# A change to a kernel

A Trainium2 kernel in Tile for eight cores. Each change is traced through the code before it is run; then its result is given, and at the end why.

## The inputs

From the reference program:

~~~python
D_MODEL = 1024
BATCH = 1
SEQ = 1024
DEPTH = 2
N_MIXERS = 2
N_META = 16
N_HEADS = 8
HEAD_DIM = D_MODEL // (2 * N_HEADS)
V_DIM = 2 * HEAD_DIM
CONV_WIDTH = 3
CONV_GROUPS = 8
D_FF = 4 * D_MODEL
Q_BLOCK = 128
RMS_EPS = 1e-6
N_ATTN_LAYERS = (DEPTH + 1) // 2
N_CONV_LAYERS = DEPTH // 2
kernel_name = 'hybrid_diffattn_shortconv_sqrelu_trunk'
_drawn_inputs = setup_float32
def setup_float32(seed: int = 0) -> dict:
    key = jax.random.key(0)
    ks = jax.random.split(key, 10)
    x = jax.random.normal(ks[0], (BATCH, SEQ, D_MODEL), jnp.float32)
    meta_tokens = jax.random.normal(ks[1], (N_META, D_MODEL), jnp.float32)
    norm_g = 1.0 + 0.05 * jax.random.normal(ks[2], (DEPTH, 4, D_MODEL), jnp.float32)
    w_in = jax.random.normal(ks[3], (DEPTH, D_MODEL, 3 * D_MODEL), jnp.float32) * D_MODEL ** -0.5
    w_out = jax.random.normal(ks[4], (DEPTH, D_MODEL, D_MODEL), jnp.float32) * D_MODEL ** -0.5
    lambda_params = 0.1 * jax.random.normal(ks[5], (N_ATTN_LAYERS, 4, HEAD_DIM), jnp.float32)
    subln_g = 1.0 + 0.05 * jax.random.normal(ks[6], (N_ATTN_LAYERS, V_DIM), jnp.float32)
    conv_w = jax.random.normal(ks[7], (N_CONV_LAYERS, CONV_WIDTH, D_MODEL), jnp.float32) * CONV_WIDTH ** -0.5
    w_up = jax.random.normal(ks[8], (DEPTH, D_MODEL, D_FF), jnp.float32) * D_MODEL ** -0.5
    w_down = jax.random.normal(ks[9], (DEPTH, D_FF, D_MODEL), jnp.float32) * D_FF ** -0.5
    return {'x': x, 'meta_tokens': meta_tokens, 'norm_g': norm_g, 'w_in': w_in, 'w_out': w_out,
            'lambda_params': lambda_params, 'subln_g': subln_g, 'conv_w': conv_w,
            'w_up': w_up, 'w_down': w_down}
def setup_float32(seed=0):
    import zlib
    import numpy as np
    out = dict(_drawn_inputs(seed))
    spreads = {}
    factors = {}
    for name, (base, spread) in spreads.items():
        noise = np.random.default_rng([zlib.crc32(name.encode()), seed]).standard_normal(out[name].shape)
        drawn = base * np.exp(spread * noise) if base else spread * noise
        out[name] = __import__('jax').numpy.asarray(drawn.astype(out[name].dtype))
    for name, factor in factors.items():
        out[name] = (out[name] * factor).astype(out[name].dtype)
    return out
def setup_inputs():
    return {k: jnp.asarray(v).astype(jnp.bfloat16) for k, v in setup_float32(0).items()}
~~~

## The kernel

This version passes the check below.

~~~python
import ml_dtypes
import numpy as np
import concourse.bass as bass
from concourse import mybir
F32 = mybir.dt.float32
BF = mybir.dt.bfloat16
ALU = mybir.AluOpType
ACTF = mybir.ActivationFunctionType
AX = mybir.AxisListType.X
GROUPS = [list(range(8))]
L = 1040
D = 1024
NB = 128
EPS = 1e-6
LAM0 = 0.8 - 0.6
T = 130
def input_shard_spec():
    return {}
def _consts():
    bf = ml_dtypes.bfloat16
    i = np.arange(128)
    ident = np.eye(128, dtype=np.float32)
    mq = np.where(i[None, :] > i[:, None], -1e30, 0.0)
    mt = mq.T
    ones = np.full((128, 128), 1.0 / D)
    cst = np.stack([ident, mq, mt, ones], axis=1).astype(bf)
    pos = np.arange(L)
    hi, lo = (pos // 8) * 8, pos % 8
    kb = np.zeros((8, 33, L), np.float32)
    qb = np.zeros((8, 33, L), np.float32)
    for h in range(8):
        s = 2.0 ** -(h + 1)
        kb[h, 0], kb[h, 1], kb[h, 2], kb[h, 3], kb[h, 32] = s * hi, s * lo, 1, 1, 1
        qb[h, 0], qb[h, 1], qb[h, 2], qb[h, 3] = 1, 1, -s * hi, -s * lo
    sel = np.zeros((8, 16, 2), np.float32)
    for r in range(8):
        sel[r, 2 * r, 0] = sel[r, 2 * r + 1, 1] = 1
    return cst, kb.astype(bf), qb.astype(bf), sel.astype(bf)
def kernel(tc, ins, outs):
    nc = tc.nc
    V, A, G, PE, SP = nc.vector, nc.scalar, nc.gpsimd, nc.tensor, nc.sync
    x = ins["x"][0]
    meta, norm_g, w_in, w_out = ins["meta_tokens"], ins["norm_g"], ins["w_in"], ins["w_out"]
    w_up, w_down = ins["w_up"], ins["w_down"]
    out = outs[0][0]
    cst_np, kb_np, qb_np, sel_np = _consts()
    cst_d = nc.inline_tensor(cst_np, name="cst")
    kb_d = nc.inline_tensor(kb_np, name="kbias")
    qb_d = nc.inline_tensor(qb_np, name="qbias")
    sel_d = nc.inline_tensor(sel_np, name="selh")
    pid = SP.partition_id()
    def mm(o, lhsT, rhs, start, stop):
        return PE.matmul(o, lhsT, rhs, start=start, stop=stop, skip_group_check=True)
    A.preload_act_table_set("natural_log_exp_and_others")
    def rsqrt(o, i, scale=1.0, bias=0.0):
        A.activation(o, i, ACTF.Ln, bias=bias, scale=scale)
        A.activation(o, o, ACTF.Exp, scale=-0.5)
    pers = tc.sbuf_pool(name="pers", bufs=1)
    wpool = tc.sbuf_pool(name="wpool", bufs=10)
    with pers as sb, wpool as wp:
        specs = []
        def add(src):
            specs.append(src)
            return len(specs) - 1
        c_out0 = [add(w_out[0, kh * 512:(kh + 1) * 512, :].rearrange("(k p) d -> p k d", p=128)) for kh in range(2)]
        c_mlp = [[], []]
        def add_mlp(l):
            for c in range(8):
                u = add(w_up[l, :, c * 512:(c + 1) * 512].rearrange("(k p) f -> p k f", p=128))
                d = add(w_down[l, c * 512:(c + 1) * 512, :].rearrange("(k p) d -> p k d", p=128))
                c_mlp[l].append((u, d))
        add_mlp(0)
        c_in1 = []
        for half in range(2):
            c_in1.append([add(w_in[1, :, j * 1024 + half * 512: j * 1024 + half * 512 + 512].rearrange("(k p) f -> p k f", p=128)) for j in range(3)])
        c_out1 = [add(w_out[1, kh * 512:(kh + 1) * 512, :].rearrange("(k p) d -> p k d", p=128)) for kh in range(2)]
        add_mlp(1)
        NBUF = 10
        wtiles = {}
        def load(i):
            if i >= len(specs):
                return
            src = specs[i]
            t = wp.tile([128, src.shape[1], src.shape[2]], BF, name="wchunk")
            SP.dma_start(out=t[:], in_=src)
            wtiles[i] = t
        def done(i):
            load(i + NBUF)
        cst = sb.tile([128, 4, 128], BF, name="cst_sb")
        A.dma_start(out=cst[:], in_=cst_d[:])
        ident, mq, mt, ones = cst[:, 0, :], cst[:, 1, :], cst[:, 2, :], cst[:, 3, :]
        gv = sb.tile([128, 128], BF, name="gv")
        A.dma_start(out=gv[0:64, :], in_=norm_g.rearrange("l n (k p) -> (l n k) p", p=128))
        A.dma_start(out=gv[64:88, :], in_=ins["conv_w"].rearrange("l w (k p) -> (l w k) p", p=128))
        A.dma_start(out=gv[88:89, :], in_=ins["subln_g"][:, :])
        lamv = sb.tile([128, 4, 64], BF, name="lamv")
        A.dma_start(out=lamv[:], in_=ins["lambda_params"].rearrange("l a b -> l (a b)").to_broadcast([128, 256]).rearrange("p (a b) -> p a b", a=4))
        gfin = sb.tile([128, 1024], BF, name="gfin")
        gT = sb.tile([128, 89], F32, name="gT")
        hres = sb.tile([128, 8, T], F32, name="hres")
        osrc = sb.tile([128, 8, T], BF, name="osrc")
        odst = sb.tile([128, 8, T], BF, name="odst")
        nlam = sb.tile([128, 1], F32, name="nlam")
        epst = sb.tile([128, 1], F32, name="epst")
        V.memset(epst[:], EPS)
        def gcol(l, n, k):
            i = (l * 4 + n) * 8 + k
            return gT[:, i:i + 1]
        def gblk(l, n, k0, k1, t):
            i = (l * 4 + n) * 8
            return gT[:, i + k0:i + k1].unsqueeze(2).to_broadcast([128, k1 - k0, t])
        with tc.sbuf_pool(name="pre", bufs=1) as pre, tc.sbuf_pool(name="pre2", bufs=2) as pre2, \
                tc.psum_pool(name="psS", bufs=2) as psS, tc.psum_pool(name="psT", bufs=2) as psT, \
                tc.psum_pool(name="psA", bufs=1) as psA:
            xt = pre.tile([128, 9, D], BF, name="xt")
            SP.dma_start(out=xt[0:16, 0, :], in_=meta[:, :])
            SP.dma_start(out=xt[16:128, 0, :], in_=x[0:112, :])
            SP.dma_start(out=xt[:, 1, :], in_=x[112:240, :])
            wqkv = pre.tile([128, 8, 3, 128], BF, name="wqkv")
            for j in range(3):
                SP.dma_start(out=wqkv[:, :, j, :], in_=w_in[0, :, bass.ds(pid * 128 + j * 1024, 128)].rearrange("(k p) c -> p k c", p=128))
            for b in range(2, 8, 2):
                SP.dma_start(out=xt[:, b:b + 2, :], in_=x[128 * b - 16:128 * b + 240, :].rearrange("(a p) d -> p a d", p=128))
            SP.dma_start(out=xt[0:16, 8, :], in_=x[1008:1024, :])
            qa = pre.tile([128, 2, L], BF, name="qa")
            ka = pre.tile([128, 2, L], BF, name="ka")
            for c in range(2):
                SP.dma_start(out=qa[64:97, c, :], in_=qb_d[bass.ds(pid, 1), :, :].rearrange("o r l -> (o r) l"))
                SP.dma_start(out=ka[64:97, c, :], in_=kb_d[bass.ds(pid, 1), :, :].rearrange("o r l -> (o r) l"))
            xo = pre.tile([128, D], BF, name="xo")
            xh = pre.tile([16, D], BF, name="xh")
            sel = pre.tile([16, 2], BF, name="sel")
            SP.dma_start(out=xo[:], in_=x[bass.ds(pid * 128, 128), :])
            A.dma_start(out=xh[0:2, :], in_=meta[14:16, :])
            for r in range(1, 8):
                A.dma_start(out=xh[2 * r:2 * r + 2, :], in_=x[128 * r - 2:128 * r, :])
            SP.dma_start(out=sel[:], in_=sel_d[bass.ds(pid, 1), :, :].rearrange("o r l -> (o r) l"))
            A.dma_start(out=gfin[:], in_=norm_g[1, 3:4, :].to_broadcast([128, 1024]))
            for i in range(NBUF):
                load(i)
            lt = pre.tile([128, 2, 64], F32, name="lt")
            ls = pre.tile([128, 2], F32, name="ls")
            V.tensor_tensor(lt[:], lamv[:, 0:4:2, :], lamv[:, 1:4:2, :], ALU.mult)
            V.reduce_sum(ls[:], lt[:], axis=AX)
            A.activation(ls[:], ls[:], ACTF.Exp)
            V.tensor_tensor(nlam[:], ls[:, 0:1], ls[:, 1:2], ALU.subtract)
            V.tensor_scalar(nlam[:], nlam[:], LAM0, None, ALU.add)
            pt = psA.tile([128, 128], BF, name="t1")
            PE.transpose(pt[:, 0:89], gv[0:89, :], ident[0:89, 0:89])
            V.tensor_copy(gT[:], pt[:, 0:89])
            for k in range(8):
                V.tensor_scalar(wqkv[:, k, :, :], wqkv[:, k, :, :], gcol(0, 0, k), None, ALU.mult)
            hT = pre.tile([128, 8, L], BF, name="hT")
            v1 = pre.tile([128, 9, 130], BF, name="v1")
            V.memset(v1[:, :, 128:129], 1.0)
            def qk(lo, hi):
                for j, dst, scale in ((0, qa, 0.125), (1, ka, 1.0)):
                    p = psT.tile([128, 512], F32, name="st")
                    for k in range(8):
                        mm(p[:, 0:hi - lo], wqkv[:, k, j, :], hT[:, k, lo:hi], k == 0, k == 7)
                    A.activation(dst[0:64, 0, lo:hi], p[0:64, 0:hi - lo], ACTF.Copy, scale=scale)
                    V.tensor_scalar(dst[0:64, 1, lo:hi], p[64:128, 0:hi - lo], scale, None, ALU.mult)
            for b in range(9):
                n = 128 if b < 8 else 16
                ss = pre2.tile([128, 1], F32, name="ss")
                junk = pre2.tile([128, D], BF, name="junk")
                if b % 3 != 2:
                    A.activation(junk[0:n, :], xt[0:n, b, :], ACTF.Square, accum_out=ss[0:n, :])
                else:
                    V.scalar_tensor_tensor(junk[0:n, :], xt[0:n, b, :], 1.0, xt[0:n, b, :], ALU.mult, ALU.mult, accum_out=ss[0:n, :])
                rsqrt(ss[0:n, :], ss[0:n, :], scale=1.0 / D, bias=epst[0:n, :])
                xn = pre2.tile([128, D], BF, name="xn")
                V.tensor_scalar(xn[0:n, :], xt[0:n, b, :], ss[0:n, :], None, ALU.mult)
                tp = psS.tile([128, 8, 128], BF, name="s")
                for k in range(8):
                    PE.transpose(tp[:, k, 0:n], xn[0:n, k * 128:(k + 1) * 128], ident[0:n, 0:n])
                if b % 2:
                    V.tensor_copy(hT[:, :, 128 * b:128 * b + n], tp[:, :, 0:n])
                else:
                    A.activation(hT[:, :, 128 * b:128 * b + n], tp[:, :, 0:n], ACTF.Copy)
                if b == 3:
                    qk(0, 512)
                if b == 7:
                    qk(512, 1024)
                if b == 8:
                    qk(1024, 1040)
                vp = psT.tile([128, 512], F32, name="st")
                for k in range(8):
                    mm(vp[0:n, 0:128], hT[:, k, 128 * b:128 * b + n], wqkv[:, k, 2, :], k == 0, k == 7)
                V.tensor_copy(v1[0:n, b, 0:128], vp[0:n, 0:128])
            for k in range(8):
                pr = psA.tile([128, T], F32, name="t1")
                mm(pr[:, 2:T], xo[:, k * 128:(k + 1) * 128], ident, True, True)
                mm(pr[:, 0:2], xh[:, k * 128:(k + 1) * 128], sel[:], True, True)
                V.tensor_copy(hres[:, k, :], pr[:])
            def maxpass(b):
                n = 128 if b < 8 else 16
                q0 = 128 * b
                nm = pre2.tile([128, 2], BF, name="nm")
                nk = min(q0 + n, 1024)
                if b == 8:
                    nmx = pre2.tile([128, 2, 2], F32, name="nmx")
                    dg = psA.tile([16, 2, 16], F32, name="t1")
                for c in range(2):
                    s = psS.tile([128, 1024], F32, name="s")
                    for k0 in range(0, nk, 512):
                        k1 = min(k0 + 512, nk)
                        dgl = b < 8 and k1 == nk
                        mm(s[0:n, k0:k1], qa[0:68, c, q0:q0 + n], ka[0:68, c, k0:k1], True, not dgl)
                        if dgl:
                            mm(s[0:n, q0:k1], ident, mq, False, True)
                    if b < 8:
                        V.tensor_reduce(nm[:, c:c + 1], s[:, 0:nk], AX, ALU.max, negate=True)
                    else:
                        mm(dg[:, c, :], qa[0:68, c, q0:q0 + n], ka[0:68, c, q0:q0 + n], True, False)
                        mm(dg[:, c, :], ident[0:16, 0:16], mq[0:16, 0:16], False, True)
                        V.tensor_reduce(nmx[0:n, c, 0:1], s[0:n, 0:nk], AX, ALU.max, negate=True)
                        V.tensor_reduce(nmx[0:n, c, 1:2], dg[:, c, :], AX, ALU.max, negate=True)
                        V.tensor_tensor(nm[0:n, c:c + 1], nmx[0:n, c, 0:1], nmx[0:n, c, 1:2], ALU.min)
                r = psA.tile([128, 2, 128], F32, name="t1")
                for c in range(2):
                    mm(r[:, c, 0:n], nm[0:n, c:c + 1].to_broadcast([n, 128]), ident[0:n, 0:n], True, True)
                V.tensor_copy(qa[96:97, :, q0:q0 + n], r[96:97, :, 0:n])
            def softmax(b):
                q0 = 128 * b
                if b < 8:
                    p = pre2.tile([128, 16, 128], BF, name="pT")
                    for j0 in range(0, b + 1, 2):
                        j1 = min(j0 + 2, b + 1)
                        st = psT.tile([128, 4, 128], F32, name="st")
                        for j in range(j0, j1):
                            for c in range(2):
                                o = st[:, (j - j0) * 2 + c, :]
                                mm(o, ka[0:97, c, 128 * j:128 * j + 128], qa[0:97, c, q0:q0 + 128], True, j < b)
                                if j == b:
                                    mm(o, ident, mt, False, True)
                        A.activation(p[:, 2 * j0:2 * j1, :], st[:, 0:2 * (j1 - j0), :], ACTF.Exp)
                    return p
                p = pre2.tile([128, 18, 16], BF, name="pT8")
                st = psT.tile([128, 18, 16], F32, name="st")
                for j in range(8):
                    for c in range(2):
                        mm(st[:, 2 * j + c, :], ka[0:97, c, 128 * j:128 * j + 128], qa[0:97, c, q0:q0 + 16], True, True)
                for c in range(2):
                    mm(st[0:16, 16 + c, :], ka[0:97, c, 1024:1040], qa[0:97, c, q0:q0 + 16], True, False)
                    mm(st[0:16, 16 + c, :], ident[0:16, 0:16], mt[0:16, 0:16], False, True)
                A.activation(p[:, 0:16, :], st[:, 0:16, :], ACTF.Exp)
                A.activation(p[0:16, 16:18, :], st[0:16, 16:18, :], ACTF.Exp)
                return p
            def av(b, p):
                n = 128 if b < 8 else 16
                o = psA.tile([128, 2, 129], F32, name="av")
                for c in range(2):
                    for j in range(b + 1):
                        kk = 128 if j < 8 else 16
                        mm(o[0:n, c, :], p[0:kk, 2 * j + c, 0:n], v1[0:kk, j, 0:129], j == 0, j == b)
                r = pre2.tile([128, 2], F32, name="r")
                V.reciprocal(r[0:n, :].unsqueeze(2), o[0:n, :, 128:129])
                V.tensor_tensor(r[0:n, 1:2], r[0:n, 1:2], nlam[0:n, :], ALU.mult)
                t = pre2.tile([128, 128], F32, name="t")
                A.activation(t[0:n, :], o[0:n, 1, 0:128], ACTF.Copy, scale=r[0:n, 1:2])
                ob = pre2.tile([128, 128], F32, name="ob")
                V.scalar_tensor_tensor(ob[0:n, :], o[0:n, 0, 0:128], r[0:n, 0:1], t[0:n, :], ALU.mult, ALU.subtract)
                os_ = pre2.tile([128, 1], F32, name="os")
                A.activation(t[0:n, :], ob[0:n, :], ACTF.Square, accum_out=os_[0:n, :])
                rsqrt(os_[0:n, :], os_[0:n, :], scale=1.0 / 128, bias=epst[0:n, :])
                on = pre2.tile([128, 128], BF, name="on")
                V.tensor_scalar(on[0:n, :], ob[0:n, :], os_[0:n, :], 1.0 - LAM0, ALU.mult, ALU.mult)
                tp = psA.tile([128, 128], BF, name="t1")
                PE.transpose(tp[:, 0:n], on[0:n, :], ident[0:n, 0:n])
                if b < 8:
                    V.tensor_scalar(osrc[:, b, 0:114], tp[:, 14:128], gT[:, 88:89], None, ALU.mult)
                if b > 0:
                    V.tensor_scalar(osrc[:, b - 1, 114:130], tp[:, 0:16], gT[:, 88:89], None, ALU.mult)
            order = [0, 1, 2, 3, 4, 8, 5, 6, 7]
            maxpass(order[0])
            prev = None
            for i, b in enumerate(order):
                if i + 1 < 9:
                    maxpass(order[i + 1])
                p = softmax(b)
                if prev is not None:
                    av(*prev)
                prev = (b, p)
            av(*prev)
        with tc.collective(replica_groups=GROUPS, shared_outs=[odst[:]], sems=1) as cc:
            (recv,) = cc.sems
            inc = cc.remote_dma_broadcast_einops(odst[:], osrc[:], remote_sem=recv, rearrange="R p S f -> S p R f")
            cc.wait_inc(recv, inc, acquire=[odst[:]])
        with tc.sbuf_pool(name="post", bufs=1) as po, tc.sbuf_pool(name="post2", bufs=3) as po2, \
                tc.psum_pool(name="psAcc", bufs=1) as psAcc, tc.psum_pool(name="psU", bufs=3) as psU, \
                tc.psum_pool(name="psM", bufs=1) as psM:
            def accs():
                return [psAcc.tile([128, 3 if i < 2 else 2, T], F32, name=f"acc{i}") for i in range(3)]
            def acc(ts, d, n):
                return ts[d // 3][:, d % 3, 0:n]
            def meansq(src, n, name):
                ms = psM.tile([128, T], F32, name="ms")
                sq = po.tile([128, 8, T], BF, name="sq")
                for i in range(3):
                    k0, k1 = 3 * i, min(3 * i + 3, 8)
                    A.activation(sq[:, k0:k1, 0:n], src(i), ACTF.Square)
                    for k in range(k0, k1):
                        mm(ms[:, 0:n], ones, sq[:, k, 0:n], k == 0, k == 7)
                return ms
            def boundary(ts, n, l, ng, l2, ng2, e2, hold, hnew, hb):
                gg = po2.tile([128, 8], F32, name="gg")
                i1, i2 = (l * 4 + ng) * 8, (l2 * 4 + ng2) * 8
                V.tensor_tensor(gg[:], gT[:, i1:i1 + 8], gT[:, i2:i2 + 8], ALU.mult)
                hg = po.tile([128, 8, T], F32, name="hg")
                G.tensor_tensor(hg[:, :, 0:n], hold, gblk(l2, ng2, 0, 8, n), ALU.mult)
                ms = meansq(lambda i: ts[i][:, 0:(3 if i < 2 else 2), 0:n], n, "ms")
                mgg = po.tile([128, 8, T], F32, name="mgg")
                mg = po.tile([128, 8, T], F32, name="mg")
                for i in range(3):
                    k0, k1 = 3 * i, min(3 * i + 3, 8)
                    V.tensor_tensor(mgg[:, k0:k1, 0:n], ts[i][:, 0:k1 - k0, 0:n], gg[:, k0:k1].unsqueeze(2).to_broadcast([128, k1 - k0, n]), ALU.mult)
                rstd = po.tile([128, T], F32, name="rstd")
                if e2 is None:
                    rsqrt(rstd[:, 0:n], ms[:, 0:n], bias=epst[:])
                else:
                    V.tensor_tensor(rstd[:, 0:n], ms[:, 0:n], e2[:, 0:n], ALU.add)
                    rsqrt(rstd[:, 0:n], rstd[:, 0:n])
                rb = lambda a, b: rstd[:, 0:n].unsqueeze(1).to_broadcast([128, b - a, n])
                for k0, k1 in ((0, 2), (2, 5), (5, 8)):
                    V.tensor_tensor(mgg[:, k0:k1, 0:n], mgg[:, k0:k1, 0:n], rb(k0, k1), ALU.mult)
                    V.tensor_tensor(hb[:, k0:k1, 0:n], mgg[:, k0:k1, 0:n], hg[:, k0:k1, 0:n], ALU.add)
                for i in range(3):
                    k0, k1 = 3 * i, min(3 * i + 3, 8)
                    V.tensor_tensor(mg[:, k0:k1, 0:n], ts[i][:, 0:k1 - k0, 0:n], gblk(l, ng, k0, k1, n), ALU.mult)
                G.tensor_tensor(mg[:, :, 0:n], mg[:, :, 0:n], rb(0, 8), ALU.mult)
                G.tensor_tensor(hnew, mg[:, :, 0:n], hold, ALU.add)
            def mlp_e2(h, n):
                ms = meansq(lambda i: h[:, 3 * i:min(3 * i + 3, 8), 0:n], n, "m2")
                e2 = po.tile([128, T], F32, name="e2")
                V.tensor_scalar(e2[:, 0:n], ms[:, 0:n], EPS, None, ALU.add)
                V.scalar_tensor_tensor(e2[:, 0:n], e2[:, 0:n], EPS, e2[:, 0:n], ALU.mult, ALU.mult)
                return e2
            def mlp(l, n, hb, down):
                pend = None
                for c in range(8):
                    iu, idn = c_mlp[l][c]
                    for f in range(4):
                        u = psU.tile([128, T], F32, name="u")
                        for k in range(8):
                            mm(u[:, 0:n], wtiles[iu][:, k, f * 128:(f + 1) * 128], hb[:, k, 0:n], k == 0, k == 7)
                        a2 = po2.tile([128, T], BF, name="a2")
                        ru = po2.tile([128, T], F32, name="ru")
                        A.activation(ru[:, 0:n], u[:, 0:n], ACTF.Relu)
                        V.tensor_tensor(a2[:, 0:n], ru[:, 0:n], ru[:, 0:n], ALU.mult)
                        if pend is not None:
                            down(*pend)
                            if pend[1] == 3:
                                done(pend[3])
                        pend = (c, f, a2, idn)
                    done(iu)
                down(*pend)
                done(pend[3])
            ts = accs()
            for h in range(8):
                w = wtiles[c_out0[h // 4]]
                for d in range(8):
                    mm(acc(ts, d, T), w[:, h % 4, d * 128:(d + 1) * 128], odst[:, h, :], h == 0 and d % 3 == 0, h == 7)
                if h % 4 == 3:
                    done(c_out0[h // 4])
            h1 = po.tile([128, 8, T], F32, name="h1")
            hb = po.tile([128, 8, T], BF, name="hb")
            boundary(ts, T, 0, 1, 0, 2, None, hres[:], h1[:], hb)
            e2 = mlp_e2(h1, T)
            ts0 = accs()
            def down0(c, f, a2, idn):
                for d in range(8):
                    mm(acc(ts0, d, T), wtiles[idn][:, f, d * 128:(d + 1) * 128], a2[:], c == 0 and f == 0 and d % 3 == 0, c == 7 and f == 3)
            mlp(0, T, hb, down0)
            h2 = po.tile([128, 8, T], F32, name="h2")
            hb1 = po.tile([128, 8, T], BF, name="hb")
            boundary(ts0, T, 0, 3, 1, 0, e2, h1[:], h2[:], hb1)
            ms = meansq(lambda i: h2[:, 3 * i:min(3 * i + 3, 8), :], T, "m3")
            rs = po.tile([128, T], F32, name="rs")
            rs2 = po.tile([128, T], F32, name="rs2")
            rsqrt(rs[:], ms[:], bias=epst[:])
            V.tensor_tensor(rs2[:], rs[:], rs[:], ALU.mult)
            N1 = 128
            gy = po.tile([128, 8, N1], BF, name="gy")
            ts1 = accs()
            for i in range(8):
                half, f = i // 4, i % 4
                ps = []
                for j in range(3):
                    u = psU.tile([128, T], F32, name="u")
                    w = wtiles[c_in1[half][j]]
                    for k in range(8):
                        mm(u[:], w[:, k, f * 128:(f + 1) * 128], hb1[:, k, :], k == 0, k == 7)
                    ps.append(u)
                cu = po2.tile([128, T], F32, name="cu")
                A.activation(cu[:], ps[1][:], ACTF.Copy)
                V.tensor_tensor(cu[:], cu[:], ps[2][:], ALU.mult)
                V.tensor_tensor(cu[:], cu[:], rs2[:], ALU.mult)
                y = po2.tile([128, N1], F32, name="y")
                cw = lambda j: gT[:, 64 + j * 8 + i:64 + j * 8 + i + 1]
                V.tensor_scalar(y[:], cu[:, 2:T], cw(2), None, ALU.mult)
                V.scalar_tensor_tensor(y[:], cu[:, 1:T - 1], cw(1), y[:], ALU.mult, ALU.add)
                V.scalar_tensor_tensor(y[:], cu[:, 0:T - 2], cw(0), y[:], ALU.mult, ALU.add)
                bg = po2.tile([128, N1], F32, name="bg")
                V.tensor_tensor(bg[:], ps[0][:, 2:T], rs[:, 2:T], ALU.mult)
                G.tensor_tensor(gy[:, i, :], bg[:], y[:], ALU.mult)
                if f == 3:
                    for j in range(3):
                        done(c_in1[half][j])
            for k in range(8):
                w = wtiles[c_out1[k // 4]]
                for d in range(8):
                    mm(acc(ts1, d, N1), w[:, k % 4, d * 128:(d + 1) * 128], gy[:, k, :], k == 0 and d % 3 == 0, k == 7)
                if k % 4 == 3:
                    done(c_out1[k // 4])
            h3 = po.tile([128, 8, T], F32, name="h3")
            hb2 = po.tile([128, 8, T], BF, name="hb")
            boundary(ts1, N1, 1, 1, 1, 2, None, h2[:, :, 2:T], h3[:, :, 0:N1], hb2)
            h3b = po.tile([128, 8, N1], BF, name="h3b")
            G.tensor_copy(h3b[:], h3[:, :, 0:N1])
            hp = psM.tile([128, 8, 128], BF, name="hp")
            for k in range(8):
                PE.transpose(hp[:, k, :], h3b[:, k, :], ident)
            ht = po.tile([128, D], F32, name="ht")
            A.activation(ht[:].rearrange("p (k c) -> p k c", k=8), hp[:], ACTF.Copy)
            jk = po.tile([128, D], BF, name="jk")
            et = po.tile([128, 1], F32, name="et")
            A.activation(jk[:], ht[:], ACTF.Square, accum_out=et[:])
            V.tensor_scalar(et[:], et[:], 1.0 / D, EPS, ALU.mult, ALU.add)
            V.scalar_tensor_tensor(et[:], et[:], EPS, et[:], ALU.mult, ALU.mult)
            ya = [psAcc.tile([128, 512], F32, name=f"acc{i}") for i in range(2)]
            def down1(c, f, a2, idn):
                for hh in range(2):
                    mm(ya[hh][:], a2[:, 0:N1], wtiles[idn][:, f, hh * 512:(hh + 1) * 512], c == 0 and f == 0, c == 7 and f == 3)
            mlp(1, N1, hb2, down1)
            yg = po.tile([128, D], F32, name="yg")
            ob = po.tile([128, D], BF, name="ob")
            sy = po.tile([128, 2], F32, name="sy")
            for hh in range(2):
                sl = slice(hh * 512, hh * 512 + 512)
                A.activation(jk[:, sl], ya[hh][:], ACTF.Square, accum_out=sy[:, hh:hh + 1])
                V.tensor_tensor(yg[:, sl], ya[hh][:], gfin[:, sl], ALU.mult)
            rt = po.tile([128, 1], F32, name="rt")
            V.tensor_tensor(rt[:], sy[:, 0:1], sy[:, 1:2], ALU.add)
            V.tensor_scalar(rt[:], rt[:], 1.0 / D, et[:], ALU.mult, ALU.add)
            rsqrt(rt[:], rt[:])
            V.scalar_tensor_tensor(ob[:], yg[:], rt[:], ht[:], ALU.mult, ALU.add)
            every = po.tile([128, 8, D], BF, name="every")
            with tc.collective(replica_groups=GROUPS, shared_outs=[every[:]], sems=1) as cc:
                (recv,) = cc.sems
                inc = cc.remote_dma_broadcast_einops(every[:], ob[:], remote_sem=recv, repeat="R p f -> S p R f")
                cc.wait_inc(recv, inc, acquire=[every[:]])
            SP.dma_start(out=out.rearrange("(r p) d -> p r d", p=128), in_=every[:])
~~~

## The check

Each version is built for the chip and then run in the instruction-level simulator with its race detector on. The run must end, and the outputs must be finite and agree with the reference within bounds. A version can fail by a data race, a semaphore race, a deadlock, NaN or inf, wrong values, a read of memory that it has not written, or a refusal by the build. The simulator fills memory that was never written with NaN and refuses most reads of bytes that still belong to an earlier tile. Tile gives a tile its slot at its first write; tiles of one tag take their slots in the order in which the code first writes them, while other ready work may be reordered; a deadlock over slots is found when the kernel is built. The race detector takes semaphore waits and drains, with what follows from them, as order. Queue order serves between TensorE's matmuls and transposes, except in the row-tile case below; on another engine it does not order a compute instruction's write after an earlier compute instruction's read, whatever the distance. It also counts as data races, when nothing orders them, two engines on one PSUM bank and 32-partition quadrant, reads included; two matmuls from different row tiles of one tiling mode into one bank and quadrant; and two Pool instructions in which different Q7 cores both read or both write the same 16 partitions, the cores being counted from each operand's start partition. A wait on an engine's compute instruction covers its earlier compute instructions. Most reads of SBUF or PSUM bytes last written under another tensor's name are refused, padding included.

## Change 1, to the kernel above

~~~diff
--- before.py
+++ after.py
@@ -23,7 +23,8 @@
     mq = np.where(i[None, :] > i[:, None], -1e30, 0.0)
     mt = mq.T
     ones = np.full((128, 128), 1.0 / D)
-    cst = np.stack([ident, mq, mt, ones], axis=1).astype(bf)
+    m0 = np.where(i[:, None] >= 16, -1e30, 0.0) * np.ones((1, 128))
+    cst = np.stack([ident, mq, mt, ones, m0], axis=1).astype(bf)
     pos = np.arange(L)
     hi, lo = (pos // 8) * 8, pos % 8
     kb = np.zeros((8, 33, L), np.float32)
@@ -56,7 +57,7 @@
         A.activation(o, i, ACTF.Ln, bias=bias, scale=scale)
         A.activation(o, o, ACTF.Exp, scale=-0.5)
     pers = tc.sbuf_pool(name="pers", bufs=1)
-    wpool = tc.sbuf_pool(name="wpool", bufs=10)
+    wpool = tc.sbuf_pool(name="wpool", bufs=13)
     with pers as sb, wpool as wp:
         specs = []
         def add(src):
@@ -75,20 +76,23 @@
             c_in1.append([add(w_in[1, :, j * 1024 + half * 512: j * 1024 + half * 512 + 512].rearrange("(k p) f -> p k f", p=128)) for j in range(3)])
         c_out1 = [add(w_out[1, kh * 512:(kh + 1) * 512, :].rearrange("(k p) d -> p k d", p=128)) for kh in range(2)]
         add_mlp(1)
-        NBUF = 10
+        NBUF = 13
+        NPRE = 10
         wtiles = {}
-        def load(i):
-            if i >= len(specs):
+        def load(i, after=None):
+            if i >= len(specs) or i in wtiles:
                 return
             src = specs[i]
             t = wp.tile([128, src.shape[1], src.shape[2]], BF, name="wchunk")
-            SP.dma_start(out=t[:], in_=src)
+            d = SP.dma_start(out=t[:], in_=src)
+            if after is not None:
+                tc.add_manual_dep(d.ins, after.ins.name, mybir.DependencyInfo(mybir.DependencyClass.Sync, mybir.DependencyReason.DATA), reason="behind the exchange")
             wtiles[i] = t
         def done(i):
             load(i + NBUF)
-        cst = sb.tile([128, 4, 128], BF, name="cst_sb")
+        cst = sb.tile([128, 5, 128], BF, name="cst_sb")
         A.dma_start(out=cst[:], in_=cst_d[:])
-        ident, mq, mt, ones = cst[:, 0, :], cst[:, 1, :], cst[:, 2, :], cst[:, 3, :]
+        ident, mq, mt, ones, m0 = (cst[:, i, :] for i in range(5))
         gv = sb.tile([128, 128], BF, name="gv")
         A.dma_start(out=gv[0:64, :], in_=norm_g.rearrange("l n (k p) -> (l n k) p", p=128))
         A.dma_start(out=gv[64:88, :], in_=ins["conv_w"].rearrange("l w (k p) -> (l w k) p", p=128))
@@ -110,33 +114,26 @@
             i = (l * 4 + n) * 8
             return gT[:, i + k0:i + k1].unsqueeze(2).to_broadcast([128, k1 - k0, t])
         with tc.sbuf_pool(name="pre", bufs=1) as pre, tc.sbuf_pool(name="pre2", bufs=2) as pre2, \
-                tc.psum_pool(name="psS", bufs=2) as psS, tc.psum_pool(name="psT", bufs=2) as psT, \
-                tc.psum_pool(name="psA", bufs=1) as psA:
-            xt = pre.tile([128, 9, D], BF, name="xt")
-            SP.dma_start(out=xt[0:16, 0, :], in_=meta[:, :])
-            SP.dma_start(out=xt[16:128, 0, :], in_=x[0:112, :])
-            SP.dma_start(out=xt[:, 1, :], in_=x[112:240, :])
+                tc.psum_pool(name="psS", bufs=3) as psS, tc.psum_pool(name="psT", bufs=2) as psT, \
+                tc.psum_pool(name="psA", bufs=2) as psA, tc.psum_pool(name="psO", bufs=1) as psO:
+            xo = pre.tile([128, D], BF, name="xo")
+            SP.dma_start(out=xo[:], in_=x[bass.ds(pid * 128, 128), :])
+            xm = pre.tile([16, D], BF, name="xm")
+            A.dma_start(out=xm[:], in_=meta[:, :])
             wqkv = pre.tile([128, 8, 3, 128], BF, name="wqkv")
             for j in range(3):
                 SP.dma_start(out=wqkv[:, :, j, :], in_=w_in[0, :, bass.ds(pid * 128 + j * 1024, 128)].rearrange("(k p) c -> p k c", p=128))
-            for b in range(2, 8, 2):
-                SP.dma_start(out=xt[:, b:b + 2, :], in_=x[128 * b - 16:128 * b + 240, :].rearrange("(a p) d -> p a d", p=128))
-            SP.dma_start(out=xt[0:16, 8, :], in_=x[1008:1024, :])
             qa = pre.tile([128, 2, L], BF, name="qa")
             ka = pre.tile([128, 2, L], BF, name="ka")
+            G.memset(qa[96:128, :, :], 0.0)
+            G.memset(ka[96:128, :, :], 0.0)
             for c in range(2):
                 SP.dma_start(out=qa[64:97, c, :], in_=qb_d[bass.ds(pid, 1), :, :].rearrange("o r l -> (o r) l"))
                 SP.dma_start(out=ka[64:97, c, :], in_=kb_d[bass.ds(pid, 1), :, :].rearrange("o r l -> (o r) l"))
-            xo = pre.tile([128, D], BF, name="xo")
             xh = pre.tile([16, D], BF, name="xh")
             sel = pre.tile([16, 2], BF, name="sel")
-            SP.dma_start(out=xo[:], in_=x[bass.ds(pid * 128, 128), :])
-            A.dma_start(out=xh[0:2, :], in_=meta[14:16, :])
-            for r in range(1, 8):
-                A.dma_start(out=xh[2 * r:2 * r + 2, :], in_=x[128 * r - 2:128 * r, :])
             SP.dma_start(out=sel[:], in_=sel_d[bass.ds(pid, 1), :, :].rearrange("o r l -> (o r) l"))
-            A.dma_start(out=gfin[:], in_=norm_g[1, 3:4, :].to_broadcast([128, 1024]))
-            for i in range(NBUF):
+            for i in range(2):
                 load(i)
             lt = pre.tile([128, 2, 64], F32, name="lt")
             ls = pre.tile([128, 2], F32, name="ls")
@@ -150,110 +147,126 @@
             V.tensor_copy(gT[:], pt[:, 0:89])
             for k in range(8):
                 V.tensor_scalar(wqkv[:, k, :, :], wqkv[:, k, :, :], gcol(0, 0, k), None, ALU.mult)
-            hT = pre.tile([128, 8, L], BF, name="hT")
-            v1 = pre.tile([128, 9, 130], BF, name="v1")
-            V.memset(v1[:, :, 128:129], 1.0)
-            def qk(lo, hi):
+            hT = pre.tile([128, 8, 8, 128], BF, name="hT")
+            hm = pre.tile([128, 8, 16], BF, name="hm")
+            hs = pre.tile([128, 2, 8, 64], BF, name="hs")
+            v1 = pre.tile([128, 8, 130], BF, name="v1")
+            G.memset(v1[:, :, 128:129], 1.0)
+            vm = pre.tile([128, 130], BF, name="vm")
+            G.memset(vm[:], 0.0)
+            G.memset(vm[0:16, 128:129], 1.0)
+            for n, xx in ((128, xo), (16, xm)):
+                ss = pre2.tile([128, 1], F32, name="ss")
+                junk = pre2.tile([128, D], BF, name="junk")
+                if n == 128:
+                    A.activation(junk[0:n, :], xx[:], ACTF.Square, accum_out=ss[0:n, :])
+                else:
+                    V.scalar_tensor_tensor(junk[0:n, :], xx[:], 1.0, xx[:], ALU.mult, ALU.mult, accum_out=ss[0:n, :])
+                rsqrt(ss[0:n, :], ss[0:n, :], scale=1.0 / D, bias=epst[0:n, :])
+                xn = pre2.tile([128, D], BF, name="xn")
+                V.tensor_scalar(xn[0:n, :], xx[:], ss[0:n, :], None, ALU.mult)
+                tp = psT.tile([128, 8, 128], BF, name="st")
+                for k in range(8):
+                    PE.transpose(tp[:, k, 0:n], xn[0:n, k * 128:(k + 1) * 128], ident[0:n, 0:n])
+                if n == 128:
+                    V.tensor_copy(hs[:, 0, :, :], tp[:, :, 0:64])
+                    A.activation(hs[:, 1, :, :], tp[:, :, 64:128], ACTF.Copy)
+                else:
+                    V.tensor_copy(hm[:], tp[:, :, 0:16])
+            with tc.collective(replica_groups=GROUPS, shared_outs=[hT[:]], sems=2) as cc:
+                for hf in range(2):
+                    inc = cc.remote_dma_broadcast_einops(hT[:].rearrange("p R k f -> p (R k) f")[:, :, hf * 64:hf * 64 + 64], hs[:, hf], remote_sem=cc.sems[hf], repeat="R p k f -> S p (R k) f")
+                    cc.wait_inc(cc.sems[hf], inc, acquire=[hT[:].rearrange("p R k f -> p (R k) f")[:, :, hf * 64:hf * 64 + 64]])
+                ag_trig = cc.last_trigger
+            for i in range(2, NPRE):
+                load(i, ag_trig)
+            A.dma_start(out=xh[0:2, :], in_=meta[14:16, :])
+            for r in range(1, 8):
+                A.dma_start(out=xh[2 * r:2 * r + 2, :], in_=x[128 * r - 2:128 * r, :])
+            A.dma_start(out=gfin[:], in_=norm_g[1, 3:4, :].to_broadcast([128, 1024]))
+            qav = lambda t, c, hf: t[0:64, c, 16:L].rearrange("p (R h f) -> p R h f", h=2, f=64)[:, :, hf, :]
+            for hf in range(2):
                 for j, dst, scale in ((0, qa, 0.125), (1, ka, 1.0)):
                     p = psT.tile([128, 512], F32, name="st")
                     for k in range(8):
-                        mm(p[:, 0:hi - lo], wqkv[:, k, j, :], hT[:, k, lo:hi], k == 0, k == 7)
-                    A.activation(dst[0:64, 0, lo:hi], p[0:64, 0:hi - lo], ACTF.Copy, scale=scale)
-                    V.tensor_scalar(dst[0:64, 1, lo:hi], p[64:128, 0:hi - lo], scale, None, ALU.mult)
-            for b in range(9):
-                n = 128 if b < 8 else 16
-                ss = pre2.tile([128, 1], F32, name="ss")
-                junk = pre2.tile([128, D], BF, name="junk")
-                if b % 3 != 2:
-                    A.activation(junk[0:n, :], xt[0:n, b, :], ACTF.Square, accum_out=ss[0:n, :])
-                else:
-                    V.scalar_tensor_tensor(junk[0:n, :], xt[0:n, b, :], 1.0, xt[0:n, b, :], ALU.mult, ALU.mult, accum_out=ss[0:n, :])
-                rsqrt(ss[0:n, :], ss[0:n, :], scale=1.0 / D, bias=epst[0:n, :])
-                xn = pre2.tile([128, D], BF, name="xn")
-                V.tensor_scalar(xn[0:n, :], xt[0:n, b, :], ss[0:n, :], None, ALU.mult)
-                tp = psS.tile([128, 8, 128], BF, name="s")
+                        mm(p[:], wqkv[:, k, j, :], hT[:, :, k, hf * 64:hf * 64 + 64], k == 0, k == 7)
+                    pv = p[:].rearrange("p (R f) -> p R f", f=64)
+                    A.activation(qav(dst, 0, hf), pv[0:64], ACTF.Copy, scale=scale)
+                    V.tensor_scalar(qav(dst, 1, hf), pv[64:128], scale, None, ALU.mult)
+                if hf == 0:
+                    for j, dst, scale in ((0, qa, 0.125), (1, ka, 1.0)):
+                        p = psT.tile([128, 512], F32, name="st")
+                        for k in range(8):
+                            mm(p[:, 0:16], wqkv[:, k, j, :], hm[:, k, :], k == 0, k == 7)
+                        A.activation(dst[0:64, 0, 0:16], p[0:64, 0:16], ACTF.Copy, scale=scale)
+                        V.tensor_scalar(dst[0:64, 1, 0:16], p[64:128, 0:16], scale, None, ALU.mult)
+            def vproj(b):
+                vp = psA.tile([128, 128], F32, name="t1")
+                if b < 0:
+                    for k in range(8):
+                        mm(vp[0:16, :], hm[:, k, :], wqkv[:, k, 2, :], k == 0, k == 7)
+                    A.activation(vm[0:16, 0:128], vp[0:16, :], ACTF.Copy)
+                    return
                 for k in range(8):
-                    PE.transpose(tp[:, k, 0:n], xn[0:n, k * 128:(k + 1) * 128], ident[0:n, 0:n])
-                if b % 2:
-                    V.tensor_copy(hT[:, :, 128 * b:128 * b + n], tp[:, :, 0:n])
-                else:
-                    A.activation(hT[:, :, 128 * b:128 * b + n], tp[:, :, 0:n], ACTF.Copy)
-                if b == 3:
-                    qk(0, 512)
-                if b == 7:
-                    qk(512, 1024)
-                if b == 8:
-                    qk(1024, 1040)
-                vp = psT.tile([128, 512], F32, name="st")
-                for k in range(8):
-                    mm(vp[0:n, 0:128], hT[:, k, 128 * b:128 * b + n], wqkv[:, k, 2, :], k == 0, k == 7)
-                V.tensor_copy(v1[0:n, b, 0:128], vp[0:n, 0:128])
-            for k in range(8):
-                pr = psA.tile([128, T], F32, name="t1")
-                mm(pr[:, 2:T], xo[:, k * 128:(k + 1) * 128], ident, True, True)
-                mm(pr[:, 0:2], xh[:, k * 128:(k + 1) * 128], sel[:], True, True)
-                V.tensor_copy(hres[:, k, :], pr[:])
+                    mm(vp[:], hT[:, b, k, :], wqkv[:, k, 2, :], k == 0, k == 7)
+                A.activation(v1[:, b, 0:128], vp[:], ACTF.Copy)
             def maxpass(b):
-                n = 128 if b < 8 else 16
-                q0 = 128 * b
+                n, q0 = (128, 16 + 128 * b) if b >= 0 else (16, 0)
+                q1 = q0 + n
                 nm = pre2.tile([128, 2], BF, name="nm")
-                nk = min(q0 + n, 1024)
-                if b == 8:
-                    nmx = pre2.tile([128, 2, 2], F32, name="nmx")
-                    dg = psA.tile([16, 2, 16], F32, name="t1")
+                nmx = pre2.tile([128, 2, 3], F32, name="nmx")
+                ch = [(k0, min(k1, q1)) for k0, k1 in ((0, 400), (400, 912), (912, L)) if k0 < q1]
                 for c in range(2):
-                    s = psS.tile([128, 1024], F32, name="s")
-                    for k0 in range(0, nk, 512):
-                        k1 = min(k0 + 512, nk)
-                        dgl = b < 8 and k1 == nk
-                        mm(s[0:n, k0:k1], qa[0:68, c, q0:q0 + n], ka[0:68, c, k0:k1], True, not dgl)
+                    for i, (k0, k1) in enumerate(ch):
+                        s = psS.tile([128, 512], F32, name="s")
+                        dgl = k1 == q1
+                        mm(s[0:n, 0:k1 - k0], qa[:, c, q0:q1], ka[:, c, k0:k1], True, not dgl)
                         if dgl:
-                            mm(s[0:n, q0:k1], ident, mq, False, True)
-                    if b < 8:
-                        V.tensor_reduce(nm[:, c:c + 1], s[:, 0:nk], AX, ALU.max, negate=True)
-                    else:
-                        mm(dg[:, c, :], qa[0:68, c, q0:q0 + n], ka[0:68, c, q0:q0 + n], True, False)
-                        mm(dg[:, c, :], ident[0:16, 0:16], mq[0:16, 0:16], False, True)
-                        V.tensor_reduce(nmx[0:n, c, 0:1], s[0:n, 0:nk], AX, ALU.max, negate=True)
-                        V.tensor_reduce(nmx[0:n, c, 1:2], dg[:, c, :], AX, ALU.max, negate=True)
-                        V.tensor_tensor(nm[0:n, c:c + 1], nmx[0:n, c, 0:1], nmx[0:n, c, 1:2], ALU.min)
+                            mm(s[0:n, q0 - k0:k1 - k0], ident[:, 0:n], mq[:, 0:n], False, True)
+                        if len(ch) == 1:
+                            V.tensor_reduce(nm[0:n, c:c + 1], s[0:n, 0:k1 - k0], AX, ALU.max, negate=True)
+                        else:
+                            V.tensor_reduce(nmx[0:n, c, i:i + 1], s[0:n, 0:k1 - k0], AX, ALU.max, negate=True)
+                if len(ch) > 1:
+                    V.tensor_reduce(nm[0:n, :], nmx[0:n, :, 0:len(ch)], AX, ALU.min)
                 r = psA.tile([128, 2, 128], F32, name="t1")
                 for c in range(2):
                     mm(r[:, c, 0:n], nm[0:n, c:c + 1].to_broadcast([n, 128]), ident[0:n, 0:n], True, True)
-                V.tensor_copy(qa[96:97, :, q0:q0 + n], r[96:97, :, 0:n])
+                A.activation(qa[96:97, :, q0:q1], r[96:97, :, 0:n], ACTF.Copy)
             def softmax(b):
-                q0 = 128 * b
-                if b < 8:
-                    p = pre2.tile([128, 16, 128], BF, name="pT")
-                    for j0 in range(0, b + 1, 2):
-                        j1 = min(j0 + 2, b + 1)
-                        st = psT.tile([128, 4, 128], F32, name="st")
-                        for j in range(j0, j1):
-                            for c in range(2):
-                                o = st[:, (j - j0) * 2 + c, :]
-                                mm(o, ka[0:97, c, 128 * j:128 * j + 128], qa[0:97, c, q0:q0 + 128], True, j < b)
-                                if j == b:
-                                    mm(o, ident, mt, False, True)
-                        A.activation(p[:, 2 * j0:2 * j1, :], st[:, 0:2 * (j1 - j0), :], ACTF.Exp)
+                if b < 0:
+                    p = pre2.tile([16, 2, 16], BF, name="pTm")
+                    st = psT.tile([16, 2, 16], F32, name="st")
+                    for c in range(2):
+                        mm(st[:, c, :], ka[:, c, 0:16], qa[:, c, 0:16], True, False)
+                        mm(st[:, c, :], ident[0:16, 0:16], mt[0:16, 0:16], False, True)
+                    A.activation(p[:], st[:], ACTF.Exp)
                     return p
-                p = pre2.tile([128, 18, 16], BF, name="pT8")
-                st = psT.tile([128, 18, 16], F32, name="st")
-                for j in range(8):
-                    for c in range(2):
-                        mm(st[:, 2 * j + c, :], ka[0:97, c, 128 * j:128 * j + 128], qa[0:97, c, q0:q0 + 16], True, True)
-                for c in range(2):
-                    mm(st[0:16, 16 + c, :], ka[0:97, c, 1024:1040], qa[0:97, c, q0:q0 + 16], True, False)
-                    mm(st[0:16, 16 + c, :], ident[0:16, 0:16], mt[0:16, 0:16], False, True)
-                A.activation(p[:, 0:16, :], st[:, 0:16, :], ACTF.Exp)
-                A.activation(p[0:16, 16:18, :], st[0:16, 16:18, :], ACTF.Exp)
+                q0 = 16 + 128 * b
+                p = pre2.tile([128, 18, 128], BF, name="pT")
+                for j0 in range(0, b + 2, 2):
+                    j1 = min(j0 + 2, b + 2)
+                    st = psT.tile([128, 4, 128], F32, name="st")
+                    for j in range(j0, j1):
+                        k0 = 0 if j == 0 else 128 * j - 112
+                        mask = m0 if (j == 0 and b == 0) else mt if j == b + 1 else None
+                        for c in range(2):
+                            o = st[:, (j - j0) * 2 + c, :]
+                            mm(o, ka[:, c, k0:k0 + 128], qa[:, c, q0:q0 + 128], True, mask is None)
+                            if mask is not None:
+                                mm(o, ident, mask, False, True)
+                    A.activation(p[:, 2 * j0:2 * j1, :], st[:, 0:2 * (j1 - j0), :], ACTF.Exp)
                 return p
             def av(b, p):
-                n = 128 if b < 8 else 16
-                o = psA.tile([128, 2, 129], F32, name="av")
+                n = 128 if b >= 0 else 16
+                o = psO.tile([128, 2, 129], F32, name="av")
                 for c in range(2):
+                    if b < 0:
+                        mm(o[0:n, c, :], p[:, c, :], vm[0:16, 0:129], True, True)
+                        continue
+                    mm(o[:, c, :], p[:, c, :], vm[:, 0:129], True, False)
                     for j in range(b + 1):
-                        kk = 128 if j < 8 else 16
-                        mm(o[0:n, c, :], p[0:kk, 2 * j + c, 0:n], v1[0:kk, j, 0:129], j == 0, j == b)
+                        mm(o[:, c, :], p[:, 2 * j + 2 + c, :], v1[:, j, 0:129], False, j == b)
                 r = pre2.tile([128, 2], F32, name="r")
                 V.reciprocal(r[0:n, :].unsqueeze(2), o[0:n, :, 128:129])
                 V.tensor_tensor(r[0:n, 1:2], r[0:n, 1:2], nlam[0:n, :], ALU.mult)
@@ -265,28 +278,37 @@
                 A.activation(t[0:n, :], ob[0:n, :], ACTF.Square, accum_out=os_[0:n, :])
                 rsqrt(os_[0:n, :], os_[0:n, :], scale=1.0 / 128, bias=epst[0:n, :])
                 on = pre2.tile([128, 128], BF, name="on")
-                V.tensor_scalar(on[0:n, :], ob[0:n, :], os_[0:n, :], 1.0 - LAM0, ALU.mult, ALU.mult)
+                G.tensor_scalar(on[0:n, :], ob[0:n, :], os_[0:n, :], 1.0 - LAM0, ALU.mult, ALU.mult)
                 tp = psA.tile([128, 128], BF, name="t1")
                 PE.transpose(tp[:, 0:n], on[0:n, :], ident[0:n, 0:n])
-                if b < 8:
-                    V.tensor_scalar(osrc[:, b, 0:114], tp[:, 14:128], gT[:, 88:89], None, ALU.mult)
-                if b > 0:
-                    V.tensor_scalar(osrc[:, b - 1, 114:130], tp[:, 0:16], gT[:, 88:89], None, ALU.mult)
-            order = [0, 1, 2, 3, 4, 8, 5, 6, 7]
+                if b >= 0:
+                    V.tensor_scalar(osrc[:, b, 2:130], tp[:], gT[:, 88:89], None, ALU.mult)
+                if b < 7:
+                    V.tensor_scalar(osrc[:, b + 1, 0:2], tp[:, n - 2:n], gT[:, 88:89], None, ALU.mult)
+            order = [-1, 0, 1, 2, 3, 4, 5, 6, 7]
             maxpass(order[0])
             prev = None
             for i, b in enumerate(order):
                 if i + 1 < 9:
                     maxpass(order[i + 1])
+                vproj(b)
                 p = softmax(b)
                 if prev is not None:
                     av(*prev)
                 prev = (b, p)
             av(*prev)
+            for k in range(8):
+                pr = psA.tile([128, T], F32, name="t1")
+                mm(pr[:, 2:T], xo[:, k * 128:(k + 1) * 128], ident, True, True)
+                mm(pr[:, 0:2], xh[:, k * 128:(k + 1) * 128], sel[:], True, True)
+                V.tensor_copy(hres[:, k, :], pr[:])
         with tc.collective(replica_groups=GROUPS, shared_outs=[odst[:]], sems=1) as cc:
             (recv,) = cc.sems
             inc = cc.remote_dma_broadcast_einops(odst[:], osrc[:], remote_sem=recv, rearrange="R p S f -> S p R f")
             cc.wait_inc(recv, inc, acquire=[odst[:]])
+            a2a_trig = cc.last_trigger
+        for i in range(NPRE, NBUF):
+            load(i, a2a_trig)
         with tc.sbuf_pool(name="post", bufs=1) as po, tc.sbuf_pool(name="post2", bufs=3) as po2, \
                 tc.psum_pool(name="psAcc", bufs=1) as psAcc, tc.psum_pool(name="psU", bufs=3) as psU, \
                 tc.psum_pool(name="psM", bufs=1) as psM:
~~~

### Trace

1. The diff by hunk.
 - `_consts`: a fifth constant `m0`; `cst` becomes [128, 5, 128].
 - `wpool` goes from 10 to 13 bufs; `NBUF = 13`, `NPRE = 10`; `load` takes `after` and adds a manual Sync edge.
 - PSUM pools: psS 3, psT 2, psA 2, new psO 1.
 - Input: the whole-sequence `xt` goes; each core keeps `xo` and `xm`.
 - Pool memsets on `qa[96:128]`, `ka[96:128]`, `v1`, `vm` (twice).
 - Normalized rows go to `hs`, then a two-semaphore broadcast into `hT` [128, 8, 8, 128].
 - Q, K and V are rebuilt from `hT` and `hm`; 16 meta columns come first, then eight blocks.
 - `maxpass`, `softmax` and `av` are reindexed from b = -1; `on` moves to Pool; the `hres` loop moves to the end.
 - Weight loads 2..9 go behind `ag_trig`, 10..12 behind `a2a_trig`.

2. Space. PSUM: tag `s` takes 3 banks, `st` 2, `t1` 2, `av` 1, which is exactly 8. The largest tiles, `[128, 512]` F32 and `[128, 8, 128]` BF, are each 2048 bytes. SBUF: 13 × 8192 = 106496; pers about 13000; pre about 42200, with `hT` 16384; pre2 about 2 × 10200. The sum is about 182 KB. The post phase replaces pre with about 64500 plus 7200, about 191 KB in all. The Trainium skill's SBUF page puts the usable part at about 208 KiB, or 212992 bytes. Space closes.

3. Weight slots. Specs are 0..41. Loads 0, 1, then 2..9, then 10..12 fill 13 slots. `done(0)` asks for 13, which takes the slot of tile 0 after its last matmul. In the first MLP `done(2)` gives 15 and the next pending step's `done(3)` gives 16, so the order stays ascending. Tile 41 comes from `done(28)`, well before its use. The triggers depend on `hs` and `osrc`, and none of the held loads feeds either. No slot cycle appears.

4. Exchange. `hs[:, 0]` takes tokens 0..63 and `hs[:, 1]` takes 64..127, each [128, 8, 64]. The destination is `hT` viewed as (R k), columns `hf*64` to `hf*64+64`; the halves are disjoint. Each half has its own semaphore, `cc.sems[hf]`, and its own `wait_inc` with an acquire of that half. Could one half's arrival satisfy the other's wait? Not with two semaphores. The internals of `cc` and `last_trigger` are not printed, so nothing is rested on them.

5. Q/K columns. `t[0:64, c, 16:L]` is 1024 wide and splits as R = 8, h = 2, f = 64. Core R's token h·64+f lands at 16 + 128R + 64h + f, the sequence position. The matmul's moving operand is [128, 8, 64], 512 elements, into a 512-wide bank. Meta columns 0..15 are written when `hf == 0`. All 1040 columns of rows 0..63 get data.

6. Rows 64..127 are now read by K = 128 matmuls. The bias DMA writes 64..96, with zeros in 68..95; the memset covers 96..127. Row 96 is rewritten by the DMA after the memset: 1 in `ka`, 0 in `qa`. `maxpass(b)` sees 0 at row 96 of its own queries and then writes the negated maximum there. No unwritten byte is read.

7. `maxpass` chunks (0,400), (400,912), (912,1040). b = -1: one chunk of 16. b = 2: q1 = 400, diagonal at 272. b = 3: second chunk (400,528), diagonal at 0. b = 7: third chunk (912,1040), diagonal at 0. Every diagonal lies inside its last chunk. `nmx` columns 0..len-1 are written before the `ALU.min` reduction, and the negated maxima need a minimum. This closes.

8. `softmax` and `av`. Key block j = 0 covers columns 0..127: the meta tokens and tokens 0..111. Those rows beyond 16 multiply zeros in `vm`. For b = 0 they might not be causal, but `m0` adds -1e30 to partitions ≥ 16; for b ≥ 1 they are causal and the exponent is bounded. j = b+1 starts at 128b+16 = q0 and gets `mt`. `p[:, 2*j+2+c]` pairs with `v1[:, j]`. Each accumulation group in a bank finishes before the next `start=True`, so the PSUM page's rule on `first_mm` is kept. Every matmul operand starts at partition 0, so the row-tile position does not move.

9. `osrc`: block b fills 2..129; its last two columns go to block b+1; b = -1 supplies columns 14..15 of the meta block to block 0. All 8 × 130 columns are written, matching the `hres` layout.

10. `G.tensor_scalar(on...)` has `ob`, `os_` and `on` in SBUF, so Pool's lack of a PSUM port does not bite. Its operands start at partition 0.

11. The new Pool sequence needs its neighbours checked:
 `G.memset(qa[96:128, :, :], 0.0)`, `G.memset(ka[96:128, :, :], 0.0)`, `G.memset(v1[:, :, 128:129], 1.0)`, `G.memset(vm[:], 0.0)`, `G.memset(vm[0:16, 128:129], 1.0)`.
 Which core writes which partitions? The check counts cores from each operand's start. For `ka[96:128]`, core 0 writes 96..111 and core 1 writes 112..127. For `v1`, starting at 0, cores 6 and 7 write those same two groups. Different cores therefore write the same 16 partitions.

12. Does different memory excuse it? The check's wording names partitions, not bytes, and counts two reads as well, so separate tensors are no excuse.

13. Does anything order the pair? The `v1` memset is the first access to `v1`; it shares no bytes with `qa` or `ka`, so no data dependency asks for a wait. No printed instruction between them on Pool waits on the memsets. The bias DMAs do wait for the memsets, but on SP, and nothing on Pool waits for SP before `v1`. The Trainium skill's GPSIMD page states that consecutive Pool instructions are not a barrier between Q7 cores and that a semaphore wait is needed; its own case is a read of another core's output, but the lack of order is the same. `vm[:]` meets `ka` the same way. In the kernel before the change every printed Pool operand starts at partition 0, so this pairing is new. A wait the builder might add for Pool cores is not in the printed lines.

14. Later Pool work starts at partition 0. The two `vm` memsets both use core 0 on partitions 0..15.

15. Weighing. Indexing, masks, space and slots close. The remaining fault is the memset of partitions 96..127 by cores 0 and 1, unordered with the full-height memsets in which cores 6 and 7 write them. It comes early and does not depend on data. The forecast is a data race between those Pool memsets; the main doubt is whether the builder places a wait there.

Verdict before the run: it fails with a data race (chance of passing: 42 in 100).

### Result

The version passed the check.

## Why change 1 passed

A near version was refused by the build:

~~~text
AssertionError: matmul: the stationary operand (lhsT) lowers to [[8192, 128], [4096, 2], [1, 64]], which must be a [K, M] pattern with exactly one free dimension (got 3 dims including the partition dim); slice or rearrange lhsT so its free dims merge (the compiler back end: "RHS AP can only have one free dimension")
~~~

From that version to this one:

~~~diff
--- before.py
+++ after.py
@@ -148,5 +148,5 @@
             for k in range(8):
                 V.tensor_scalar(wqkv[:, k, :, :], wqkv[:, k, :, :], gcol(0, 0, k), None, ALU.mult)
-            hT = pre.tile([128, 2, 8, 8, 64], BF, name="hT")
+            hT = pre.tile([128, 8, 8, 128], BF, name="hT")
             hm = pre.tile([128, 8, 16], BF, name="hm")
             hs = pre.tile([128, 2, 8, 64], BF, name="hs")
@@ -176,6 +176,6 @@
             with tc.collective(replica_groups=GROUPS, shared_outs=[hT[:]], sems=2) as cc:
                 for hf in range(2):
-                    inc = cc.remote_dma_broadcast_einops(hT[:, hf].rearrange("p R k f -> p R (k f)"), hs[:, hf].rearrange("p k f -> p (k f)"), remote_sem=cc.sems[hf], repeat="R p f -> S p R f")
-                    cc.wait_inc(cc.sems[hf], inc, acquire=[hT[:, hf]])
+                    inc = cc.remote_dma_broadcast_einops(hT[:].rearrange("p R k f -> p (R k) f")[:, :, hf * 64:hf * 64 + 64], hs[:, hf], remote_sem=cc.sems[hf], repeat="R p k f -> S p (R k) f")
+                    cc.wait_inc(cc.sems[hf], inc, acquire=[hT[:].rearrange("p R k f -> p (R k) f")[:, :, hf * 64:hf * 64 + 64]])
                 ag_trig = cc.last_trigger
             for i in range(2, NPRE):
@@ -190,5 +190,5 @@
                     p = psT.tile([128, 512], F32, name="st")
                     for k in range(8):
-                        mm(p[:], wqkv[:, k, j, :], hT[:, hf, :, k, :], k == 0, k == 7)
+                        mm(p[:], wqkv[:, k, j, :], hT[:, :, k, hf * 64:hf * 64 + 64], k == 0, k == 7)
                     pv = p[:].rearrange("p (R f) -> p R f", f=64)
                     A.activation(qav(dst, 0, hf), pv[0:64], ACTF.Copy, scale=scale)
@@ -209,5 +209,5 @@
                     return
                 for k in range(8):
-                    mm(vp[:], hT[:, :, b, k, :], wqkv[:, k, 2, :], k == 0, k == 7)
+                    mm(vp[:], hT[:, b, k, :], wqkv[:, k, 2, :], k == 0, k == 7)
                 A.activation(v1[:, b, 0:128], vp[:], ACTF.Copy)
             def maxpass(b):
~~~

The layout of `hT` is where the near version broke. One buffer serves two readers: the V projection uses it as the stationary operand, and Q/K uses it as the moving one. With `hT` as [128, 8, 8, 128], `mm(vp[:], hT[:, b, k, :], wqkv[:, k, 2, :], k == 0, k == 7)` takes 128 adjacent elements, one free dimension. The moving read `hT[:, :, k, hf * 64:hf * 64 + 64]` keeps two free dimensions, and this build accepted it.

The near version stored the halves apart, as [128, 2, 8, 8, 64], and read `hT[:, :, b, k, :]`. The two halves of one block then lie 8 × 8 × 64 = 4096 elements apart, the `[4096, 2], [1, 64]` of the message, which cannot merge; the build refused it. The rule comes from the message: lhsT must have exactly one free dimension.

Each half still has its own semaphore. `wait_inc` only declares a count; this core's later reads of the acquired columns wait for it. A Q/K read needs its half, a `vproj` read both.

The Pool memsets at partitions 96 and 0 raised no report. That something orders them is only inferred from the pass; which wait or completed instruction does so is not shown by the printed lines.

On a chip. No chip run of this version is shown, and a pass in the simulator leaves that open.

The trace in hindsight. Step 13 went wrong, and with it step 15, whose "remaining fault" and verdict rest on it. Step 13 moved from "No printed instruction between them on Pool waits on the memsets" to an unordered pair. Tile adds semaphore waits of its own, so a missing printed wait between these Pool memsets shows nothing, and step 13 itself admitted that a builder wait might exist. The core map of step 11 is right (`ka[96:128]` on cores 0 and 1, `v1` on 6 and 7), and the hazard is real; what orders this pair cannot be read from the printed lines.

Step 5 tested the moving operand's element count but no step tested the new stationary operand `hT[:, b, k, :]` in `vproj`, the place the near version failed. The shape on `hT = pre.tile([128, 8, 8, 128], BF, name="hT")` would have closed it.

Step 14's remark that later Pool work starts at partition 0 holds for the printed operands. Step 3's slot order and step 4's separate semaphores stand.

To carry over. When a buffer is re-laid out for a split exchange, check each matmul that takes it as lhsT for a single mergeable free dimension. Under Tile, absence of a printed wait does not by itself show that two Pool instructions are unordered.
